# A change to a kernel

A Trainium2 kernel in Tile. Each change is traced through the code before it is run; then its result is given, and at the end why.

## The inputs

From the reference program:

~~~python
D_MODEL = 1024
BATCH = 1
SEQ = 512
DEPTH = 1
CHUNK = 64
CONV_CH = D_MODEL
CONV_WIDTH = 31
SG_WIDTH = D_MODEL
SG_HEADS = 8
SG_HEAD_DIM = SG_WIDTH // SG_HEADS
SG_BLOCK = 128
N_GROUPS = 4
EXPERTS_PER_GROUP = 8
N_EXPERTS = N_GROUPS * EXPERTS_PER_GROUP
TOP_K = 2
D_EXPERT = D_MODEL // 2
EXPERT_BLOCK = 256
IN_COLS = 2 * CONV_CH + 2 * SG_WIDTH + 2 * D_MODEL
EPS = 1e-6
DEPTH_2 = 2
N_META = 16
MIX_WIDTH = D_MODEL
ATTN_WIDTH = MIX_WIDTH // 2
CONV_WIDTH_2 = MIX_WIDTH - ATTN_WIDTH
HEAD_DIM = 64
N_Q_HEADS = ATTN_WIDTH // HEAD_DIM
N_KV_HEADS = 2
GROUP = N_Q_HEADS // N_KV_HEADS
KV_WIDTH = N_KV_HEADS * HEAD_DIM
CONV_GROUPS = 8
CONV_K = 3
WINDOW = 128
BLOCK = 128
LEAD_PAD = BLOCK - N_META
ROPE_THETA = 500000.0
ROT_DIM = HEAD_DIM // 4
D_FF = 4 * D_MODEL
IN_WIDTH = ATTN_WIDTH + 2 * KV_WIDTH + 3 * CONV_WIDTH_2
_drawn_inputs = setup_inputs
def setup_inputs(seed=0):
    out = dict(first_inputs(seed))
    for name, value in second_inputs(seed + 1).items():
        if name != "x":
            out[name + "_2"] = value
    return out
def setup_inputs(seed=0):
    import zlib
    import numpy as np
    out = dict(_drawn_inputs(seed))
    spreads = {}
    factors = {'sg_ln_g': 8.712,
     'b_sg': 18.482,
     'b_router_group': 50.854,
     'b_router_expert': 31.675,
     'sinks_2': 8.0,
     'conv_b': 3.312,
     'conv_ln_g': 5.864,
     'conv_ln_b': 6.898,
     'b_conv_out': 2.813,
     'sg_ln_b': 23.046,
     'b_sg_out': 3.339,
     'b_out': 3.79,
     'norm_ffn_g': 5.009}
    for name, (base, spread) in spreads.items():
        noise = np.random.default_rng([zlib.crc32(name.encode()), seed]).standard_normal(out[name].shape)
        drawn = base * np.exp(spread * noise) if base else spread * noise
        out[name] = __import__('jax').numpy.asarray(drawn.astype(out[name].dtype))
    for name, factor in factors.items():
        out[name] = (out[name] * factor).astype(out[name].dtype)
    return out
~~~

## The kernel

This version passes the check below. Parts that the changes do not touch are left out, as marked.

~~~python
from collections import deque
from contextlib import ExitStack
import numpy as np
import concourse.bacc as _bacc
import concourse.bass as bass
import concourse.tile as tile
from concourse import mybir
from concourse.bass import ds
from concourse.bass_utils import run_bass_kernel_spmd
F32 = mybir.dt.float32
F32R = mybir.dt.float32r
BF16 = mybir.dt.bfloat16
# ... lines 13 to 15 left out
AX = mybir.AxisListType
PSUM = bass.MemoryType.PSUM
D = 1024
KC = 8
T = 512
# ... lines 21 to 23 left out
UNIT = 1024
NE = 32
NSTAT = 2
NHEAVY = 6
KEY = 1024
NLIGHT = 8
EARLY = 3
# ... lines 31 to 39 stand in the diff
CKS = 39
PARTS = 5
COMB = 18
CWAIT = 3
GWAIT = 2
# ... lines 45 to 51 stand in the diff
        "end": (4, 8, 10, 15, 18, 21, 1, 4, 5),
    },
    {
        "conv": (7, 14, 15, 15, 24, 24, 1, 4, 5), "mlp": (4, 8, 11, 11, 18, 20, 1, 4, 5),
# ... lines 56 to 58 left out
SLOTS = (
    {
        "norm": 40, "rows": 49, "rest": 50, "keys": 54, "q0": 59, "q1": 59, "vrows": 61, "q2": 65, "q3": 70,
# ... lines 62 to 84 left out
        self.at, n = {}, 0
# ... lines 86 to 90 left out
    ("g_mix", 8), ("b_a1", 8), ("b_a2", 8), ("b_u", 8), ("b_ga", 8), ("b_gb", 8),
    ("conv_b", 8), ("cln_g", 8), ("cln_b", 8), ("b_co", 8), ("b_so", 8), ("b_out", 8),
    ("g_ffn", 8), ("g_fin", 8), ("g_sg", 8), ("conv_w", 8 * TAPS),
# ... lines 94 to 100 stand in the diff
    def __init__(self, nc, raw, parts, ahead):
        self.nc, self.raw, self.parts, self.ahead = nc, raw, parts, ahead
        self.todo, self.ready, self.split = deque(), deque(), 0
        self.late, self.loaded, self.lag = deque(), deque(), False
        self.n, self.spare = 0, {}
    def plan(self, *sources):
        self.todo.extend((s, True) for s in sources)
    def plan_raw(self, *sources):
        self.todo.extend((s, False) for s in sources)
# ... lines 110 to 116 left out
        hi = self.parts.tile([128, UNIT], F32R, tag="whi", name="whi")
        lo = self.parts.tile([128, UNIT], F32R, tag="wlo", name="wlo")
# ... lines 119 to 128 left out
    def begin(self, n, parts):
        src, m = [self.todo.popleft()[0] for _ in range(n)], UNIT // parts
        w = [self.raw.tile([128, UNIT], F32, tag="raw", name="raw") for _ in range(n)]
        for _ in range(n):
            self.ready.append((self.parts.tile([128, UNIT], F32R, tag="whi", name="whi"),
                               self.parts.tile([128, UNIT], F32R, tag="wlo", name="wlo")))
            self.split += 1
        pieces = [(i, slice(j * m, j * m + m)) for j in range(parts) for i in range(n)]
        self.cuts = deque((w[i], self.ready[i], s) for i, s in pieces)
        return [lambda i=i, s=s: self.nc.sync.dma_start(w[i][:, s], src[i][:, s]) for i, s in pieces]
    def cut(self, n):
        for _ in range(n):
            w, (hi, lo), s = self.cuts.popleft()
            self.nc.scalar.activation(hi[:, s], w[:, s], AF.Copy)
            self.nc.vector.tensor_tensor(lo[:, s], w[:, s], hi[:, s].bitcast(F32), op=ALU.subtract)
    def load(self, n):
        while self.todo and len(self.loaded) < n:
            src, cut = self.todo.popleft()
# ... lines 147 to 158 stand in the diff
        if u[1] is not None:
            self.split -= 1
        return u
    def prefetch(self, n):
        while (self.todo or self.loaded) and (not self.ready or self.split < n and len(self.ready) - self.split < 6):
            self._emit()
class Kernel:
    def __init__(self, tc, a, dbg=None):
        self.tc, self.nc, self.a, self.dbg = tc, tc.nc, a, dbg or {}
        self.bg = deque()
# ... lines 169 to 173 left out
        self.nc.vector.tensor_tensor(lo, src, hi.bitcast(F32), op=ALU.subtract)
    def mm3(self, out, whi, wlo, xhi, xlo, first, last):
        mm = self.nc.tensor.matmul
        mm(out, whi, xhi, start=first, stop=False)
        mm(out, whi, xlo, start=False, stop=False)
        mm(out, wlo, xhi, start=False, stop=last)
    def dense(self, ps, x, w=None, ks=range(KC)):
# ... lines 181 to 184 left out
    def mm3x(self, out, shi, slo, whi, wlo, first, last):
        mm = self.nc.tensor.matmul
        mm(out, shi, whi, start=first, stop=False)
        mm(out, shi, wlo, start=False, stop=False)
        mm(out, slo, whi, start=False, stop=last)
# ... lines 190 to 211 left out
        self.nc.tensor.matmul(ps, self.ones, diag, start=True, stop=True)
    def consts(self, pool):
# ... lines 214 to 216 left out
        self.ones = pool.tile([128, 128], F32, name="ones")
# ... lines 218 to 231 left out
    def cst(self, name, n=None):
        o, w = CS.at[name]
        return self.cs[:, o:o + (n or w)]
    def col(self, name, i):
        o, _ = C1.at[name]
        return self.c1[:, o + i:o + i + 1]
    TT = [(i * 128, 128) for i in range(NT)]
    def chunk(self, name, dt=F32):
        return self.ck.tile([128, T], dt, tag="ck", bufs=CKS, name=name)
    def bank(self, name, shape=(128, T)):
        return self.ps.tile(list(shape), F32, tag="bank", bufs=8, name=name)
    def block1(self, x1):
        nc, tc, a, ws = self.nc, self.tc, self.a, self.ws
        chunk, bank, col = self.chunk, self.bank, self.col
        tt, ts, stt, act = nc.vector.tensor_tensor, nc.vector.tensor_scalar, nc.vector.scalar_tensor_tensor, nc.scalar.activation
        mm = nc.tensor.matmul
        bg, lanes, due, state = deque(), deque(), [], {"credit": 0.0}
# ... lines 249 to 270 left out
        held = []
# ... lines 272 to 279 left out
        def later(steps, f):
            due.append([steps, f])
# ... lines 282 to 287 left out
        def products(ps, x, ahead=4):
# ... lines 289 to 295 left out
        with ExitStack() as es:
            rp = es.enter_context(tc.tile_pool(name="rp1", bufs=1, side="right", reuse_waits="tile"))
# ... lines 298 to 338 left out
                act(rp.tile([128, 1], F32, name="early"), self.eps, AF.Sigmoid)
# ... lines 340 to 465 left out
                            return bass.AP(tensor=a["rows"].tensor, offset=a["rows"].offset + i * D + h * T, ap=[[0, n], [1, T]])
# ... lines 467 to 513 left out
            def sg_bias():
                for h in range(2):
                    pw = bank("pw")
# ... lines 517 to 519 left out
            def sg_rows(i):
                pw = bank("pw")
# ... lines 522 to 545 left out
            def head(h):
# ... lines 547 to 589 left out
            def conv_out(c, p):
                stt(ga[c], p, col("b_co", c), ga[c], op0=ALU.add, op1=ALU.mult)
                tt(mixb[c], mixb[c], ga[c], op=ALU.add)
                mix.append((chunk("mh", F32R), chunk("ml", F32R)))
                self.split(*mix[c], mixb[c])
            p = [bank("p") for _ in range(3)]
# ... lines 596 to 600 left out
                conv_out(c, p[c])
        return mix
    def mixed(self, x1, mix, rp, rt):
# ... lines 604 to 609 stand in the diff
            nc.sync.dma_start(x[c], self.a["xT"][c])
        acc, hg = self.chunk("acc"), [None] * KC
        tok = rt.tile([128, NT, D], F32, name="tok")
        pl = [self.bank("pl") for _ in range(NT)]
        def tokens(c):
# ... lines 615 to 617 left out
            p = self.bank("pt")
# ... lines 619 to 621 left out
        early = [self.bank("p") for _ in range(2)]
# ... lines 623 to 643 left out
                nc.scalar.activation(rp.tile([128, 1], F32, name="warm"), self.eps, AF.Sqrt)
        tokens(KC - 1)
        return acc, tok, pl
    def warm(self, n, bank=None):
        p = (bank or self.bank)("warm")
        for _ in range(n):
            self.nc.tensor.matmul(p.rearrange("p (a b) -> p a b", a=4), self.ones_b,
                                  self.ones_b[:, None, :].to_broadcast([128, 4, 128]), start=True, stop=True)
    def router(self, acc, tok, pl, rp):
        nc, a = self.nc, self.a
        V, tt = nc.vector, nc.vector.tensor_tensor
        def new(name, *shape, dt=F32, pool=None):
            return (pool or rp).tile([128] + list(shape), dt, name=name)
        def keep(name, *shape, dt=F32):
            return new(name, *shape, dt=dt, pool=self.cp)
        def first(name, vals, m, iota, n):
            e = new(name + "_e", NT, n)
            tt(e, vals, m[:, :, None].to_broadcast([128, NT, n]), op=ALU.is_equal)
            io = iota[:, None, :].to_broadcast([128, NT, n])
            tt(e, e, io, op=ALU.mult)
            i = new(name + "_i", NT)
            V.tensor_reduce(i, e, op=ALU.min, axis=AX.X)
# ... lines 666 to 674 stand in the diff
        for t in range(NT):
            V.scalar_tensor_tensor(L[:, t], pl[t][:, :n], r[:, t:t + 1], br, op0=ALU.mult, op1=ALU.add)
        hh, hl = [[None] * 2 for _ in range(NT)], [[None] * 2 for _ in range(NT)]
        for h in range(2):
            for t in range(NT):
                hh[t][h] = self.chunk("hh", F32R)
                nc.scalar.activation(hh[t][h], tok[:, t, h * 512:h * 512 + 512], AF.Copy, scale=r[:, t:t + 1])
        self.hh, self.hl = hh, hl
        def lower(h):
            for t in range(NT):
                hl[t][h] = self.chunk("hl", F32R)
# ... lines 686 to 689 left out
        V.tensor_reduce(gm, gl, op=ALU.max, axis=AX.X)
# ... lines 691 to 695 left out
        e8 = new("e8", NT, 8)
        V.tensor_reduce(e8, m4.rearrange("p t g e -> p t e g"), op=ALU.add, axis=AX.X)
        v1, v2 = new("v1", NT), new("v2", NT)
        V.tensor_reduce(v1, e8, op=ALU.max, axis=AX.X)
        o1 = first("e1", e8, v1, self.cst("e8"), 8)
        V.scalar_tensor_tensor(e8, o1, -3.0e38, e8, op0=ALU.mult, op1=ALU.add)
        V.tensor_reduce(v2, e8, op=ALU.max, axis=AX.X)
        o2 = first("e2", e8, v2, self.cst("e8"), 8)
        A = []
# ... lines 705 to 708 left out
        A = [t.rearrange("p t g e -> p t (g e)") for t in A]
        As, Ab = new("As", NT, NE), new("Ab", NT, NE, dt=BF16)
        tt(Ab, A[0], A[1], op=ALU.add)
        tt(As, A[0], A[1], op=ALU.add)
# ... lines 713 to 722 left out
        cum, cnt = new("cum", NT, NE), new("cnt", NE)
        V.tensor_copy(cum, pk[:, :NT * NE].rearrange("p (t e) -> p t e", e=NE))
        self.rw = rw = keep("rw", NT, 64)
        V.scalar_tensor_tensor(rw[:, :, 0:NE], cum, 1.0, As, op0=ALU.add, op1=ALU.mult)
# ... lines 727 to 735 stand in the diff
            nc.scalar.activation(gd, gd, AF.Exp)
            nc.scalar.activation(ex, ex, AF.Exp)
            tt(gd[:, :, 0:1], gd[:, :, 0:1], gd[:, :, 1:2], op=ALU.add)
            tt(gd[:, :, 2:3], gd[:, :, 2:3], gd[:, :, 3:4], op=ALU.add)
            gs = new("gs", NT)
            tt(gs[:, :, None], gd[:, :, 0:1], gd[:, :, 2:3], op=ALU.add)
            V.scalar_tensor_tensor(w[0], ex, 1.0, gs, op0=ALU.add, op1=ALU.mult)
            V.reciprocal(w[0], w[0])
            tt(w[1], ex, w[0], op=ALU.mult)
            tt(tw, A[0], w[0][:, :, None].to_broadcast([128, NT, NE]), op=ALU.mult)
# ... lines 746 to 770 stand in the diff
                nc.tensor.transpose(pq[:64, t * 128:(t + 1) * 128], rw[:, t], self.ident)
            rwT = self.chunk("rwT")
            nc.scalar.activation(rwT[:64], pq[:64], AF.Copy)
            self.rwT = rwT
        def placed():
            pp = self.bank("pp")
            for t in range(NT):
                nc.tensor.matmul(pp[:, t * 64:(t + 1) * 64], self.rwT[:64, t * 128:(t + 1) * 128], perm[:64],
# ... lines 779 to 783 left out
        def keys():
# ... lines 785 to 787 left out
            V.scalar_tensor_tensor(junk, cnt, 1.0, self.cst("eye32"), op0=ALU.mult, op1=ALU.mult, accum_out=cc)
            tt(kc, cum, pk_[:, None, :].to_broadcast([128, NT, NE]), op=ALU.add)
            for i in range(2):
                tt(tw, A[i], kc, op=ALU.mult)
                k = keep(f"key{i}", NT)
                V.tensor_reduce(k, tw, op=ALU.add, axis=AX.X)
                self.key.append(k)
            for i in range(2):
                kd.append(self.chunk("kd"))
                self.diag(kd[i], self.key[i], self.TT)
        def keys_rows(i):
            pb, kb = self.bank("pb"), self.chunk("keyb")
# ... lines 800 to 807 stand in the diff
            over, self.nov, self.oov = new("over", NE), keep("nov", NE), keep("oov", NE)
            tt(over, pn[:, :NE], self.cst("cap"), op=ALU.subtract)
            V.tensor_scalar(self.nov, over, 0.0, None, op0=ALU.is_gt)
            for i in range(1, 4):
                V.scalar_tensor_tensor(self.nov, over, float(128 * i), self.nov, op0=ALU.is_gt, op1=ALU.add)
            self.ntot = keep("ntot", 1, dt=I32)
            with nc.allow_low_precision(reason="a small count"):
                V.tensor_reduce(self.ntot, self.nov, op=ALU.add, axis=AX.X)
        def starts(i):
            g = self.chunk("gt").rearrange("p (a b) -> p a b", b=NE)
            tt(g, self.cst("iota32")[:, None, :].to_broadcast([128, 16, NE]),
               self.cst("iota32")[:, i * 16:i * 16 + 16, None].to_broadcast([128, 16, NE]), op=ALU.is_lt)
            tt(g, g, self.nov[:, None, :].to_broadcast([128, 16, NE]), op=ALU.mult)
            V.tensor_reduce(self.oov[:, i * 16:i * 16 + 16], g, op=ALU.add, axis=AX.X)
# ... lines 822 to 853 stand in the diff
                        out.append(due.pop(0))
                due = [("down", g, b, k) for k in range(4)]
        return out + due
    def expert_units(self):
        we, nc = self.a["we"], self.nc
        state = {}
        def src(p, j):
            def get():
                if p < NSTAT:
                    return we[p, j]
                if p not in state:
                    state[p] = nc.sync.value_load(self.eoi[0:1, p:p + 1], min_val=0, max_val=NE - 1)
# ... lines 866 to 880 stand in the diff
        P = []
# ... lines 882 to 894 stand in the diff
    def gather(self, g, *cs):
        blocks, P = self.groups[g], self.onehot[g]
        n = 128 * len(blocks)
        pg = [self.bank("pg") for _ in cs]
        for s, src in enumerate((self.hh, self.hl)):
            for p, c in zip(pg, cs):
                for t in range(NT):
                    self.nc.tensor.matmul(p[:, :n], src[t][c // 4][:, (c % 4) * 128:(c % 4) * 128 + 128],
                                          P[t], start=s == t == 0, stop=s == 1 and t == NT - 1)
        for p, c in zip(pg, cs):
            self.nc.scalar.activation(self.gathered(g, c), p[:, :n], AF.Copy)
    def gathered(self, g, c):
        n = 128 * len(self.groups[g])
        k = T // n
        return self.xg[g][c // k][:, c % k * n:c % k * n + n]
    def experts(self, x1, rp, rest):
        nc, ws = self.nc, self.ws
# ... lines 912 to 928 stand in the diff
        acc = {}
# ... lines 930 to 945 stand in the diff
            V.tensor_copy(us, acc["gu"][1])
            return gs, us
        def hidden(g, b, gs, us):
            pt = [self.bank("gT"), self.bank("uT")]
            for src, dst in zip((gs, us), pt):
                for f in range(4):
                    s = slice(f * 128, f * 128 + 128)
                    nc.tensor.transpose(dst[:, s], src[:, s], self.ident)
            h = hs[g, b] = self.chunk("hs")
            nc.scalar.activation(h, pt[0], AF.Silu)
            V.tensor_tensor(h, h, pt[1], op=ALU.mult)
# ... lines 957 to 985 stand in the diff
            else:
                both = [rp.tile([128, UNIT], F32R, tag="y", bufs=6, name="y") for _ in range(2)]
            for h in range(2):
                yh, yl = (t[:, h * T:h * T + T] for t in both)
                nc.scalar.activation(yh, py[h], AF.Copy, scale=wc)
                V.scalar_tensor_tensor(yl, py[h], wc, yh.bitcast(F32), op0=ALU.mult, op1=ALU.subtract)
                ys.append((yh, yl))
            return ys, pt
        def combine(batch, c, bank=self.bank):
            pc = bank("pc")
            last = len(batch) - 1
# ... lines 997 to 1002 left out
        class Spread:
            def __init__(self):
                self.pieces, self.left, self.credit = deque(), 1, 0.0
            def put(self, pieces, slots, wait):
                self.pieces.extend(pieces)
                self.left, self.credit, self.wait = slots, 0.0, wait
            def slot(self, n=1):
                if self.pieces:
                    self.left -= n
                    self.wait -= n
                    if self.wait < 0:
                        self.credit += n * len(self.pieces) / max(self.left + n, 1)
                        self.run(int(self.credit + 1e-6))
            def run(self, n):
                for _ in range(min(n, len(self.pieces))):
                    self.credit -= 1
                    self.pieces.popleft()()
        gathers, combines = Spread(), Spread()
        def slot(n=1):
            gathers.slot(n)
            combines.slot(n)
        def later(batch):
# ... lines 1025 to 1057 stand in the diff
                    ahead = steps.index(("gu", g + 1, 0, 0)) - i
                    gathers.put([lambda g=g, c=c: self.gather(g + 1, c) for c in range(KC)]
                                + [lambda g=g: setup_weights(g + 1)], ahead - 1, GWAIT if g else 0)
# ... lines 1061 to 1071 stand in the diff
        tt, ts, stt = V.tensor_tensor, V.tensor_scalar, V.scalar_tensor_tensor
        ctr = rp.tile([128, 1], F32, name="ctr")
        V.memset(ctr, 0.0)
        n = nc.values_load(self.ntot[0:1, 0:1], min_val=0, max_val=NE + 16)
        with tc.For_i(0, n, 1):
            def new(name, *shape, dt=F32):
                return rp.tile([128] + list(shape), dt, name=name)
            d, m, kk = new("od", NE), new("om", NE), new("ok", NE)
            ts(d, self.oov, ctr, -1.0, op0=ALU.subtract, op1=ALU.mult)
            tt(m, self.nov, d, op=ALU.is_gt)
            stt(m, d, 0.0, m, op0=ALU.is_ge, op1=ALU.mult)
            stt(kk, self.cst("iota32"), float(KEY), self.cst("cap"), op0=ALU.mult, op1=ALU.add)
            stt(kk, d, 128.0, kk, op0=ALU.mult, op1=ALU.add)
            key, ef, ei = new("okey", 1), new("oef", 1), new("oei", 1, dt=I32)
            stt(kk, kk, 1.0, m, op0=ALU.mult, op1=ALU.mult, accum_out=key)
            stt(m, m, 1.0, self.eo, op0=ALU.mult, op1=ALU.mult, accum_out=ef)
# ... lines 1088 to 1096 stand in the diff
                w0, w1 = (self.wts[i][:, t:t + 1] for i in range(2))
                ts(P[:, s], io, k0, None, op0=ALU.is_equal)
                stt(P[:, s], io, k1, P[:, s], op0=ALU.is_equal, op1=ALU.add)
                ts(Pw[:, s], io, k0, w0, op0=ALU.is_equal, op1=ALU.mult)
                ts(Pt[:, s], io, k1, w1, op0=ALU.is_equal, op1=ALU.mult)
            tt(Pw, Pw, Pt, op=ALU.add)
            pw = self.bank("pw")
            for t in range(NT):
                mm(pw[:, 0:1], Pw[:, t * 128:t * 128 + 128], self.ones[:, 0:1], start=t == 0, stop=t == NT - 1)
            wc = new("owc", 1)
            V.tensor_copy(wc, pw[:, 0:1])
            xs = []
            for q in range(2):
                p = self.bank("pg")
                for j in range(4):
                    o = p[:, j * 128:j * 128 + 128]
                    for t in range(NT):
# ... lines 1114 to 1124 stand in the diff
                for h in range(2):
                    c = 2 * (j // 2) + h
                    mm(pgu[j % 2], xs[c // 4][:, (c % 4) * 128:(c % 4) * 128 + 128], weights(j, h),
# ... lines 1128 to 1139 stand in the diff
            for k in range(4):
                for h in range(2):
# ... lines 1142 to 1151 stand in the diff
                pc = self.bank("pc")
                mm(pc, ys[c // 4][:, (c % 4) * 128:(c % 4) * 128 + 128], PT, start=True, stop=True)
                tt(x1[c], x1[c], pc, op=ALU.add)
    NM = 16
    N2 = 528
    MID = 272
# ... lines 1158 to 1160 left out
    def pair(self, name):
        return self.p2.tile([128, 2, 512], F32, tag="mm", bufs=3, name=name)
# ... lines 1163 to 1175 left out
    def products(self, units, outs, x, hook=None, order=range(KC)):
        mm = self.nc.tensor.matmul
# ... lines 1178 to 1185 left out
    def parts(self, ps, meta):
# ... lines 1187 to 1190 left out
    def dense2(self, x, meta=True, hook=None):
        u, ps = self.ws.get(), self.pair("p")
        self.products([u], [self.parts(ps, meta)], x, hook)
        return self.whole(ps, meta)
    class Maker:
        def __init__(self, order, *stages):
            self.order, self.stages, self.n = list(order), stages, 0
        def step(self):
# ... lines 1199 to 1206 left out
    def leave(self, x, meta, evac, chain, make, at):
        us, ps = [self.ws.get(2) for _ in range(3)], [self.pair("p") for _ in range(3)]
# ... lines 1209 to 1227 left out
    def enter(self, x, meta, chain, makers, evac, at, order=range(KC)):
        us, ps = [self.ws.get(2 - i) for i in range(3)], [self.pair("p") for _ in range(3)]
# ... lines 1230 to 1248 left out
    class Chain:
        def __init__(self, k, mean, meta, cols=None):
            self.k, self.mean, self.meta, self.cols = k, mean, meta, cols
            self.acc = [k.c2.tile([128, k.MID], F32, tag="acc", bufs=4, name="acc") for _ in range(2)]
# ... lines 1253 to 1308 left out
                t = k.c2.tile([128, 4], F32, tag="pw", bufs=4, name="pw")
# ... lines 1310 to 1320 left out
                t = [k.c2.tile([128, 4], F32, tag="pw", bufs=4, name="pw") for _ in range(2)]
# ... lines 1322 to 1330 left out
        o, _ = C2.at[name]
# ... lines 1332 to 1339 left out
    def block2(self, h, left, out):
        nc, a = self.nc, self.a
        V = nc.vector
        tt, ts, stt = V.tensor_tensor, V.tensor_scalar, V.scalar_tensor_tensor
# ... lines 1344 to 1361 left out
        of, op = C1.at["g_fin"][0], C2.at["pre"][0]
# ... lines 1363 to 1397 left out
        us, ps = [self.ws.get(2 - i) for i in range(3)], [self.pair("p") for _ in range(3)]
        self.products(us, [self.parts(p, True) for p in ps], aa, first)
        early = []
# ... lines 1401 to 1439 left out
        for l in range(2):
# ... lines 1441 to 1559 left out
            def tile(t):
                u = Tile()
                u.nq, u.q0 = 128, NM + t * 128
                u.k0 = 0 if t == 0 else u.q0 - 128
                u.ncol = 144 if t == 0 else 256
                u.m0 = 256 - u.ncol
                own = vtok[:, t * 128:t * 128 + 128]
                if t == 0:
                    u.blocks = [(0, NM, vmeta), (NM, 128, own)]
                else:
                    u.blocks = [(0, 128, vtok[:, t * 128 - 128:t * 128]), (128, 128, own)]
                return u
# ... lines 1572 to 1692 left out
            sq, hid, ff = Chain(mean, meta), [], []
            early = []
# ... lines 1695 to 1698 left out
            pw = None
            for qt in range(4):
# ... lines 1701 to 1707 left out
                else:
                    hid = []
# ... lines 1710 to 1717 left out
                for c in range(KC if qt < 3 else 5):
# ... lines 1719 to 1727 left out
                    if qt == 2 and c == 0:
                        pw = sq.powers()
# ... lines 1730 to 1737 left out
            if last:
                def put(make):
                    def out_(hf):
                        order, normed, plus = make(hf)
# ... lines 1742 to 1752 left out
            else:
                aa, early = [None] * KC, []
# ... lines 1755 to 1775 left out
def rope_consts():
    d = np.arange(128) % 64
    pos = np.arange(528, dtype=np.float32)
    inv = np.power(np.float32(500000.0), -np.arange(0, 16, 2, dtype=np.float32) / np.float32(16)).astype(np.float32)
    ang = (pos[None, :] * inv[d % 8][:, None]).astype(np.float32).astype(np.float64)
    on = (d < 16)[:, None]
# ... lines 1782 to 1789 left out
    ok = np.where(j < 128, j > q, j - 128 <= q)
    return tab, rot, np.where(ok, 0.0, -1.0e30).astype(np.float32)
def shape_consts():
    p, rows = np.arange(128), lambda v: np.broadcast_to(np.asarray(v), (128, len(v)))
    e = np.arange(NE)
    v = {
        "ident": p[:, None] == p, "tri": p[:, None] < p, "ii": p[:, None] % 64 == np.arange(64),
        "eye32": p[:, None] % 32 == e,
        "iota64": rows(np.arange(64)), "iota128": rows(p), "iota32": rows(e),
        "g4": rows(np.arange(4) - 4), "e8": rows(np.arange(8) - 8),
# ... lines 1800 to 1806 stand in the diff
    f = lambda n: np.asarray(i[n], dtype=np.float32)
    w_in, b_in = f("w_in")[0], f("b_in")[0]
    blocks = [w_in[:, j * D:(j + 1) * D] for j in range(6)]
    bb = [b_in[j * D:(j + 1) * D] for j in range(6)]
    cols = lambda v: v.reshape(-1, 128).T
    o = {}
    o["xT"] = np.ascontiguousarray(f("x")[0].T.reshape(KC, 128, T))
# ... lines 1814 to 1853 left out
        c2.append(np.concatenate([v[n] for n in C2.at], axis=1))
# ... lines 1855 to 1865 left out
def body(tc, a):
    nc = tc.nc
    with ExitStack() as es:
# ... lines 1869 to 1871 left out
        parts = es.enter_context(tc.tile_pool(name="parts", bufs=PARTS))
        es.enter_context(tc.manual_schedule())
        k.consts(cp)
        k.ws = Stream(nc, raw, parts, 3)
        k.ws.plan(*[a["w1"][i] for i in range(a["w1"].shape[0])])
        k.expert_units()
        k.ws.plan(*[a["w2"][i] for i in range(a["w2"].shape[0])])
# ... lines 1879 to 1883 left out
        with ExitStack() as e1:
            k.ck = e1.enter_context(tc.tile_pool(name="ck", bufs=1))
            k.ps = e1.enter_context(tc.tile_pool(name="ps", bufs=1, space=PSUM))
            mix = k.block1(x2)
# ... lines 1888 to 1893 stand in the diff
                    left = k.experts(x2, rp, rest)
        k.c2 = es.enter_context(tc.tile_pool(name="c2", bufs=1, reuse_waits="tile"))
        k.p2 = es.enter_context(tc.tile_pool(name="p2", bufs=1, space=PSUM, reuse_waits="tile"))
        k.block2(h, left, a["out"])
def kernel(**inputs):
    arrays = pack(inputs)
    nc = _bacc.Bacc("TRN2", target_bir_lowering=False, num_devices=1)
    a = {n: nc.dram_tensor(f"in_{n}", v.shape, F32, kind="ExternalInput").ap() for n, v in arrays.items()}
    a["out"] = nc.dram_tensor("out_0", [KC, 128, T], F32, kind="ExternalOutput").ap()
# ... lines 1903 to 1906 left out
~~~

## The check

Each version is built for the chip and then run in the instruction-level simulator with its race detector on. The run must end, and the outputs must be finite and agree with the reference within bounds. A version can fail by a data race, a semaphore race, a deadlock, NaN or inf, wrong values, a read of memory that it has not written, or a refusal by the build. The simulator fills memory that was never written with NaN and refuses most reads of bytes that still belong to an earlier tile. Tile gives a tile its slot at its first write; tiles of one tag take their slots in the order in which the code first writes them, while other ready work may be reordered; a deadlock over slots is found when the kernel is built.

## Change 1, to the kernel above

~~~diff
--- before.py
+++ after.py
@@ -31,9 +31,12 @@
 STEP = 0.66
 LATE = 2
 LOAD = 5
+NCH = 6
 EXTRA = 6
 RING = 18
 TAIL = 8
+AHEAD = 14
+OVER = 3
 RST = 10
 POS = (1, 3, 4)
 RAW = 8
@@ -45,7 +48,7 @@
 FIRST = 4
 NFIN = 2
 SQL = 3
-ORDER = ("QH", "LH", "QH", "LH", "QH", "LH", "QL")
+ORDER = ("MH",) * 6 + ("MM",)
 TURNS = (
     {
         "conv": (4, 12, 15, 16, 24, 24, 2, 4, 8), "mlp": (6, 10, 12, 15, 14, 24, 1, 4, 6),
@@ -94,7 +97,7 @@
 ])
 CS = Cols([
     ("ident", 128), ("tri", 128), ("ii", 64), ("eye32", 32), ("iota64", 64), ("iota128", 128), ("iota32", 32),
-    ("g4", 4), ("e8", 8), ("sort", 32), ("cap", 32), ("off", 1), ("pid", 1), ("p64", 1), ("p32", 1),
+    ("g4", 4), ("e8", 8), ("sort", 32), ("cap", 32), ("off", 1), ("pid", 1), ("p64", 1), ("p3", 1),
 ])
 C2 = Cols([("pre", 8), ("post", 8), ("mpre", 8), ("mpost", 8), ("ag", 4), ("cg", 4), ("cw", 12)])
 class Stream:
@@ -147,12 +150,18 @@
             new = self.spare.get(self.n)
             w = new() if new else self.raw.tile([128, UNIT], F32, tag="raw", name="raw")
             self.n += 1
-            self.nc.sync.dma_start(w, src() if callable(src) else src)
+            s = src() if callable(src) else src
+            if isinstance(w, list):
+                for i, t in enumerate(w):
+                    self.nc.sync.dma_start(t, s[:, i * T:i * T + T])
+            else:
+                self.nc.sync.dma_start(w, s)
             self.loaded.append((w, cut))
     def take(self):
         if not self.ready:
             self._emit()
-        return self.ready.popleft()[0]
+        w = self.ready.popleft()[0]
+        return w if isinstance(w, list) else [w[:, :T], w[:, T:]]
     def get(self, ahead=None):
         self.prefetch(1 + (self.ahead if ahead is None else ahead))
         u = self.ready.popleft()
@@ -604,6 +613,8 @@
         nc = self.nc
         wr = rp.tile([128, KC, 4 + NE], F32, name="wr")
         nc.sync.dma_start(wr, self.a["wr"])
+        self.br, br = rp.tile([128, 4 + NE], F32, name="br"), self.a["br"]
+        nc.sync.dma_start(self.br, bass.AP(tensor=br.tensor, offset=br.offset, ap=[[0, 128], [1, 4 + NE]]))
         x = []
         for c in range(KC):
             x.append(self.chunk("x0"))
@@ -666,9 +677,7 @@
             o = new(name + "_o", NT, n)
             tt(o, io, i[:, :, None].to_broadcast([128, NT, n]), op=ALU.is_equal)
             return o
-        n = 4 + NE
-        br = new("br", n)
-        nc.sync.dma_start(br, bass.AP(tensor=a["br"].tensor, offset=a["br"].offset, ap=[[0, 128], [1, n]]))
+        n, br = 4 + NE, self.br
         pr, r = self.bank("pr"), new("r", NT)
         self.rstd_cols(pr, r, self.TT, acc, self.mean[:, :1])
         L = new("L", NT, n)
@@ -727,9 +736,8 @@
         V.tensor_scalar(rw[:, :, 0:NE], rw[:, :, 0:NE], -1.0, None, op0=ALU.add)
         V.tensor_copy(cnt, pn[:, :NE])
         tw, junk = new("tw", NT, NE), new("junk", NE)
-        pos, perm = new("pos", NE), new("perm", 64)
+        pos, perm, pc = new("pos", NE), new("perm", 64), new("pc", 1)
         w = self.wts = [keep("w1", NT), keep("w2", NT)]
-        gt = [self.chunk("gt") for _ in range(2)]
         def weights():
             ex = new("ex", NT)
             tt(ex, v2, v1, op=ALU.subtract)
@@ -746,25 +754,25 @@
             tt(rw[:, :, NE:], A[1], w[1][:, :, None].to_broadcast([128, NT, NE]), op=ALU.mult)
             tt(rw[:, :, NE:], rw[:, :, NE:], tw, op=ALU.add)
         def order():
-            ck = new("ck", NE)
+            ck, own = new("ck", NE), new("own", 1)
             V.scalar_tensor_tensor(ck, cnt, float(NE), self.cst("sort"), op0=ALU.mult, op1=ALU.add)
-            for i in range(2):
-                g = gt[i].rearrange("p (a b) -> p a b", b=NE)
-                tt(g, ck[:, None, :].to_broadcast([128, 16, NE]),
-                   ck[:, i * 16:i * 16 + 16, None].to_broadcast([128, 16, NE]), op=ALU.is_gt)
-                V.tensor_reduce(pos[:, i * 16:i * 16 + 16], g, op=ALU.add, axis=AX.X)
-            pc = new("pc", 1)
-            V.scalar_tensor_tensor(junk, pos, 1.0, self.cst("eye32"), op0=ALU.mult, op1=ALU.mult, accum_out=pc)
-            V.tensor_scalar(pc, pc, self.cst("off"), None, op0=ALU.add)
-            V.tensor_scalar(perm, self.cst("iota64"), pc, None, op0=ALU.is_equal)
+            V.scalar_tensor_tensor(junk, ck, 1.0, self.cst("eye32"), op0=ALU.mult, op1=ALU.mult, accum_out=own)
+            V.scalar_tensor_tensor(junk, ck, own, self.ones[:, :NE], op0=ALU.is_gt, op1=ALU.mult, accum_out=pc)
+            po = new("po_", 1)
+            V.tensor_scalar(po, pc, self.cst("off"), None, op0=ALU.add)
+            V.tensor_scalar(perm, self.cst("iota64"), po, None, op0=ALU.is_equal)
         def order_pe():
-            weights()
             po = self.bank("po")
             nc.tensor.matmul(po[:, :NE], self.cst("pid")[:NE].to_broadcast([NE, 128]), perm[:NE, :NE],
                              start=True, stop=True)
+            nc.tensor.matmul(po[:, NE:2 * NE], pc[:NE].to_broadcast([NE, 128]), self.cst("eye32")[:NE],
+                             start=True, stop=True)
+            return po
+        def order_end(po):
             self.eo, self.eoi = keep("eo", NE), keep("eoi", NE, dt=I32)
             V.tensor_copy(self.eoi, po[:, :NE])
             V.tensor_copy(self.eo, po[:, :NE])
+            V.tensor_copy(pos, po[:, NE:2 * NE])
         def rows():
             pq = self.bank("pq")
             for t in range(NT):
@@ -800,8 +808,6 @@
             nc.tensor.matmul(pb, self.ones, kd[i], start=True, stop=True)
             nc.scalar.activation(kb, pb, AF.Copy)
             self.keyb.append(kb)
-        def pause():
-            pass
         def overs():
             pn = self.bank("pn")
             nc.tensor.matmul(pn[:, :NE], cc[:NE].to_broadcast([NE, 128]), perm[:NE, :NE], start=True, stop=True)
@@ -822,32 +828,35 @@
         def begin():
             self.xg, self.onehot = {}, {}
             self.setup(0)
-            self.warm(8)
+            self.warm(12)
+            order()
             lower(0)
+            self.gather(0, 0, 1, 2, 3)
+            po = order_pe()
             lower(1)
-            self.gather(0, 0, 1, 2, 3)
-            order()
+            order_end(po)
             self.gather(0, 4, 5)
             self.gather(0, 6, 7)
-        return begin, [order_pe, rows, placed, keys, pause, pause, lambda: keys_rows(0), lambda: keys_rows(1), overs, lambda: starts(0), lambda: starts(1)]
+        return begin, ([weights, rows, placed, keys], [lambda: keys_rows(0), lambda: keys_rows(1)],
+                       [overs, lambda: starts(0), lambda: starts(1)])
     @staticmethod
     def places():
         o = NSTAT + NHEAVY
         left = {
-            "H": [[p] for p in range(NSTAT, o)],
-            "L": [[p, p + 1] for p in range(o, o + NLIGHT, 2)],
-            "Q": [list(range(p, p + 4)) for p in range(o + NLIGHT, NE, 4)],
+            "H": [[(p, 0, 128)] for p in range(NSTAT, o)],
+            "M": [[(p, 0, 64), (p + NLIGHT, 64, 32), (p + 2 * NLIGHT, 96, 32)] for p in range(o, o + NLIGHT)],
         }
-        groups = [[list(range(NSTAT))]]
+        groups = [[[(p, 64 * p, 64) for p in range(NSTAT)]]]
         for pair in ORDER:
             groups.append([left[x].pop(0) for x in pair])
         assert not any(left.values())
         return groups
     @staticmethod
     def steps(groups):
-        out, due = [], []
+        out = [("gu", 0, 0, i) for i in range(8)] + [("down", 0, 0, k) for k in range(4)]
+        due = []
         for g, blocks in enumerate(groups):
-            for b in range(len(blocks)):
+            for b in range(len(blocks) if g else 0):
                 for i in range(8):
                     out.append(("gu", g, b, i))
                     while due and i >= FIRST + (7 - FIRST) * (4 - len(due)) // 4:
@@ -866,15 +875,22 @@
                 return we[ds(state[p], 1), j].rearrange("o p n -> (o p) n")
             return get
         groups = self.groups = self.places()
-        for kind, g, b, j in self.steps(groups):
-            self.ws.plan_raw(*[src(p, j + 8 * (kind == "down")) for p in groups[g][b]])
-        first = self.a["w1"].shape[0] - 2
+        steps = [[src(p, j + 8 * (kind == "down")) for p, _, _ in groups[g][b]] for kind, g, b, j in self.steps(groups)]
+        head, steps = sum(steps[:12], []), steps[12:]
+        self.ws.plan_raw(*head[16:], *head[NCH:16], *head[:NCH])
+        for units in steps:
+            self.ws.plan_raw(*units)
+        first, n = self.a["w1"].shape[0] - 2, len(head)
         for e in range(12 * NE - TAIL):
-            i = e if e < RING else (e - EXTRA) % RING
-            if e in range(RING, RING + EXTRA) or i < RAW:
-                continue
-            tag = ("whi", "wlo")[(i - RAW) % 2]
-            self.ws.spare[first + e] = lambda tag=tag: self.ws.parts.tile([128, UNIT], F32, tag=tag, name="ew")
+            i = (e - n - EXTRA) % RING if e >= n + EXTRA else (e + RING - RAW) % RING if e < RING else None
+            if i is not None and i < RING - RAW:
+                tag = ("whi", "wlo")[i % 2]
+                self.ws.spare[first + e] = lambda tag=tag: self.ws.parts.tile([128, UNIT], F32, tag=tag, name="ew")
+        for e in range(RING, n):
+            self.ws.spare[first + e] = lambda: [self.chunk("cw") for _ in range(2)]
+    def preload(self):
+        u = [self.ws.take() for _ in range(12 * NSTAT)]
+        self.head = deque(u[-NCH:] + u[8:-NCH] + u[:8])
     def setup(self, g):
         blocks, table = self.groups[g], self.rwp if g else self.rw
         nb = len(blocks)
@@ -882,13 +898,16 @@
         for i in range(2):
             pt = self.chunk("P", F32R)[:, :2 * nb * 128].rearrange("p (t n) -> p t n", t=2)
             for b, ps in enumerate(blocks):
-                n = len(ps)
-                m = 128 // n
-                io = self.cst("iota128", m)
-                self.nc.vector.tensor_tensor(
-                    pt[:, :, b * 128:b * 128 + 128].rearrange("p t (q j) -> p t q j", q=n),
-                    io[:, None, None, :].to_broadcast([128, 2, n, m]),
-                    table[:, 2 * i:2 * i + 2, ps[0]:ps[0] + n, None].to_broadcast([128, 2, n, m]), op=ALU.is_equal)
+                for m in sorted({m for _, _, m in ps}):
+                    own = [(p, o) for p, o, n in ps if n == m]
+                    n, p, o = len(own), own[0][0], b * 128 + own[0][1]
+                    step = own[1][0] - p if n > 1 else 1
+                    io = self.cst("iota128", m)
+                    self.nc.vector.tensor_tensor(
+                        pt[:, :, o:o + n * m].rearrange("p t (q j) -> p t q j", q=n),
+                        io[:, None, None, :].to_broadcast([128, 2, n, m]),
+                        table[:, 2 * i:2 * i + 2, p:p + (n - 1) * step + 1:step, None].to_broadcast([128, 2, n, m]),
+                        op=ALU.is_equal)
             P += [pt[:, 0], pt[:, 1]]
         self.xg[g] = [self.chunk("xg") for _ in range(2 * nb)]
         self.onehot[g] = P
@@ -912,17 +931,16 @@
         V, mm = nc.vector, nc.tensor.matmul
         groups, xg, onehot = self.groups, self.xg, self.onehot
         wsl, hs = {}, {}
-        first = self.a["w1"].shape[0] - 2 + RING
+        first = self.a["w1"].shape[0] - 2 + 12 * NSTAT
         for i in range(EXTRA):
             ws.spare[first + i] = lambda: rp.tile([128, UNIT], F32, tag="y", bufs=6, name="spare")
         def setup_weights(g):
             table = self.rwp if g else self.rw
             pw = self.bank("pw")
             for b, ps in enumerate(groups[g]):
-                m = 128 // len(ps)
-                for q, p in enumerate(ps):
+                for p, o, m in ps:
                     for t in range(NT):
-                        mm(pw[q * m:q * m + m, b:b + 1], onehot[g][t][:, b * 128 + q * m:b * 128 + q * m + m].bitcast(F32),
+                        mm(pw[o:o + m, b:b + 1], onehot[g][t][:, b * 128 + o:b * 128 + o + m].bitcast(F32),
                            table[:, t, NE + p:NE + p + 1], start=t == 0, stop=t == NT - 1)
             wsl[g] = rp.tile([128, 2], F32, tag="wsl", bufs=4, name="wsl")
             V.tensor_copy(wsl[g][:, :len(groups[g])], pw[:, :len(groups[g])])
@@ -930,16 +948,14 @@
         def gu(g, b, j):
             if j == 0:
                 acc["gu"] = self.bank("gate"), self.bank("up")
-            n = len(groups[g][b])
-            m = 128 // n
-            w = [ws.take() for _ in range(n)]
+            ps = groups[g][b]
+            w = [ws.take() if g else self.head.popleft() for _ in ps]
             po = acc["gu"][j % 2]
             for kk in range(2):
                 c = 2 * (j // 2) + kk
                 x = self.gathered(g, c)[:, b * 128:b * 128 + 128]
-                for q in range(n):
-                    mm(po[q * m:q * m + m], x[:, q * m:q * m + m], w[q][:, kk * 512:kk * 512 + 512],
-                       start=c == 0, stop=c == KC - 1)
+                for (_, o, m), u in zip(ps, w):
+                    mm(po[o:o + m], x[:, o:o + m], u[kk], start=c == 0, stop=c == KC - 1)
         def gu_end():
             gs, us = self.chunk("gs"), self.chunk("us")
             nc.scalar.activation(gs, acc["gu"][0], AF.Copy)
@@ -957,29 +973,27 @@
         def to_tokens(g, b, final):
             ps = groups[g][b]
             base = rp.tile([128, 1], F32, tag="base", bufs=2, name="base")
-            V.tensor_scalar(base, self.cst({1: "pid", 2: "p64", 4: "p32"}[len(ps)]), float(ps[0] * KEY), None, op0=ALU.add)
+            V.tensor_scalar(base, self.cst({1: "pid", 2: "p64", 3: "p3"}[len(ps)]), float(ps[0][0] * KEY), None, op0=ALU.add)
             pt = ws.parts.tile([128, UNIT], F32R, tag="whi", name="PT")[:, :T] if final else self.chunk("PT", F32R)
             V.tensor_scalar(pt, self.keyb[0], base, None, op0=ALU.is_equal)
             V.scalar_tensor_tensor(pt, self.keyb[1], base, pt.bitcast(F32), op0=ALU.is_equal, op1=ALU.add)
             return pt
         def down(g, b, k, final):
-            n = len(groups[g][b])
-            m = 128 // n
+            ps = groups[g][b]
             if k == 0:
-                acc["y"] = to_tokens(g, b, final), [self.bank("y0"), self.bank("y1")]
-            pt, py = acc["y"]
-            w = [ws.take() for _ in range(n)]
+                acc["y"] = [self.bank("y0"), self.bank("y1")]
+            py = acc["y"]
+            w = [ws.take() if g else self.head.popleft() for _ in ps]
             if final and k == 0:
                 ws.load(LOAD)
             if final and k == 3:
                 ws.prefetch(LATE)
             for h in range(2):
-                for q in range(n):
+                for q, ((_, o, m), u) in enumerate(zip(ps, w)):
                     i = (h + q) % 2
-                    mm(py[i][q * m:q * m + m], hs[g, b][:, k * 128 + q * m:k * 128 + q * m + m], w[q][:, i * 512:i * 512 + 512],
-                       start=k == 0, stop=k == 3)
+                    mm(py[i][o:o + m], hs[g, b][:, k * 128 + o:k * 128 + o + m], u[i], start=k == 0, stop=k == 3)
         def down_end(g, b, final):
-            pt, py = acc["y"]
+            pt, py = to_tokens(g, b, final), acc["y"]
             ys, wc = [], wsl[g][:, b:b + 1]
             if final:
                 both = [ws.parts.tile([128, UNIT], F32R, tag=n, name="y") for n in ("whi", "wlo")]
@@ -1025,33 +1039,40 @@
             if batch:
                 combines.run(99)
                 combines.put([lambda c=c: combine(batch, c) for c in range(KC)], COMB, CWAIT)
+        early, keyrows, rest = rest
+        early = dict(zip((1, 3, 4, 5, 7), early + [lambda: setup_weights(0)]))
         rest = deque(rest)
         batch, prev = [], None
-        rest.insert(8, lambda: setup_weights(0))
         steps = self.steps(groups)
         for i, (kind, g, b, j) in enumerate(steps):
             if kind == "down":
                 final = i >= len(steps) - 4
                 if final and j == 0:
-                    later(batch)
-                    batch = []
                     combines.run(len(combines.pieces) - 5)
                     hidden(*prev)
-                    combines.run(len(combines.pieces) - 3)
+                if not g and j == 0:
+                    gathers.run(2)
+                    hidden(*prev)
+                    gathers.run(2)
+                    prev = None
                 down(g, b, j, final)
-                slot()
+                if final:
+                    combines.run(2)
+                else:
+                    slot()
+                if not g and j < 2:
+                    keyrows[j]()
                 if j == 3:
                     batch.append(down_end(g, b, final))
                     if final:
                         combines.run(99)
                         self.warm(WARM1)
-                        self.overflow(x1, rp)
                         return [lambda bank, c=c: combine(batch, c, bank) for c in range(KC)]
                     if len(batch) == 2:
                         later(batch)
                         batch = []
                 continue
-            if b == 0 and j == (0 if g else POS[2] + 1):
+            if b == 0 and j == (0 if g else 5):
                 gathers.run(99)
                 if g + 1 < len(groups):
                     self.setup(g + 1)
@@ -1061,11 +1082,17 @@
             gu(g, b, j)
             if j == 1 and prev:
                 hidden(*prev)
-            if rest and (j > 1 if g else j in POS or j > POS[2]):
+            if not g and j in early:
+                early[j]()
+            if g and rest and j > 1:
                 rest.popleft()()
             slot()
             if j == 7:
                 prev = (g, b) + gu_end()
+                if (g, b) == (OVER, len(groups[g]) - 1):
+                    gathers.run(99)
+                    ws.load(AHEAD)
+                    self.overflow(x1, rp)
     def overflow(self, x1, rp):
         nc, tc = self.nc, self.tc
         V, mm = nc.vector, nc.tensor.matmul
@@ -1088,9 +1115,10 @@
             V.tensor_copy(ei, ef)
             ts(ctr, ctr, 1.0, None, op0=ALU.add)
             e = nc.sync.value_load(ei[0:1, 0:1], min_val=0, max_val=NE - 1)
-            io = self.chunk("oio")[:, :128]
+            buf = [self.chunk("o") for _ in range(6)]
+            io = buf[0][:, :128]
             ts(io, self.cst("iota128"), key, None, op0=ALU.add)
-            P, Pw, Pt = self.chunk("oP"), self.chunk("oPw"), self.chunk("oPt")
+            P, Pw, Pt = buf[1:4]
             for t in range(NT):
                 s = slice(t * 128, t * 128 + 128)
                 k0, k1 = (self.key[i][:, t:t + 1] for i in range(2))
@@ -1114,11 +1142,11 @@
                         for i, src in enumerate((self.hh, self.hl)):
                             mm(o, src[t][q][:, j * 128:j * 128 + 128].bitcast(F32), P[:, t * 128:t * 128 + 128],
                                start=t + i == 0, stop=t + i == NT)
-                xs.append(self.chunk("ox"))
+                xs.append(buf[4 + q])
                 V.tensor_copy(xs[q], p)
             pgu = [self.bank("gate"), self.bank("up")]
             def weights(j, h):
-                w = self.chunk("ow")
+                w = buf[(0, 2, 3)[(2 * j + h) % 3]]
                 nc.sync.dma_start(w, self.a["we"][ds(e, 1), j].rearrange("o p n -> (o p) n")[:, h * 512:h * 512 + 512])
                 return w
             for j in range(8):
@@ -1128,12 +1156,12 @@
                        start=c == 0, stop=c == KC - 1)
             gus, pT = [], []
             for i in range(2):
-                gus.append(self.chunk("ogu"))
+                gus.append(buf[(1, 4)[i]])
                 V.tensor_copy(gus[i], pgu[i])
                 pT.append(self.bank("oT"))
                 for f in range(4):
                     mm(pT[i][:, f * 128:f * 128 + 128], gus[i][:, f * 128:f * 128 + 128], self.ident, start=True, stop=True)
-            hid = self.chunk("oh")
+            hid = buf[5]
             nc.scalar.activation(hid, pT[0], AF.Silu)
             tt(hid, hid, pT[1], op=ALU.mult)
             py = [self.bank("y0"), self.bank("y1")]
@@ -1142,10 +1170,10 @@
                     mm(py[h], hid[:, k * 128:k * 128 + 128], weights(8 + k, h), start=k == 0, stop=k == 3)
             base = new("obase", 1)
             ts(base, self.cst("pid"), key, None, op0=ALU.add)
-            PT = self.chunk("oPT")
+            PT = buf[1]
             ts(PT, self.keyb[0], base, None, op0=ALU.is_equal)
             stt(PT, self.keyb[1], base, PT, op0=ALU.is_equal, op1=ALU.add)
-            ys = [self.chunk("oy") for _ in range(2)]
+            ys = [buf[4], buf[0]]
             for h in range(2):
                 ts(ys[h], py[h], wc, None, op0=ALU.mult)
             for c in range(KC):
@@ -1800,7 +1828,7 @@
         "sort": rows(NE - 1 - e + np.where(e < NSTAT, (NSTAT - e) * 2 ** 17, 0)),
         "cap": rows(np.select([e < NSTAT, e < NSTAT + NHEAVY, e < NSTAT + NHEAVY + NLIGHT], [64, 128, 64], 32)),
         "off": np.where((p >= 32) & (p < 64), 32, 0)[:, None], "pid": p[:, None], "p64": p[:, None] % 64 + KEY * (p[:, None] // 64),
-        "p32": p[:, None] % 32 + KEY * (p[:, None] // 32),
+        "p3": np.where(p < 64, p, p % 32 + KEY * np.where(p < 96, 8, 16))[:, None],
     }
     return np.concatenate([v[n] for n in CS.at], axis=1).astype(np.float32)
 def pack(i):
@@ -1888,6 +1916,7 @@
             with tc.tile_pool(name="rs", bufs=1, side="right", reuse_waits="tile") as rs:
                 with tc.tile_pool(name="rt", bufs=1, side="right", reuse_waits="tile") as rt:
                     acc, tok, pl = k.mixed(x2, mix, rs, rt)
+                    k.preload()
                     begin, rest = k.router(acc, tok, pl, rs)
                     begin()
                 with tc.tile_pool(name="rp", bufs=1, side="right", reuse_waits="tile") as rp:
~~~

### Trace

1. Hunks in order.
- Constants NCH, AHEAD, OVER, and `ORDER = ("MH",) * 6 + ("MM",)`.
- Column `p32` becomes `p3`.
- `load` accepts a list of two half tiles; `take` returns two halves.
- `br` is loaded in `mixed`.
- The `gt` chunks go; `order` ranks through `own`/`pc`; `po` holds two products; `order_end` is new.
- `begin` is reordered and `rest` becomes three lists.
- `places` and `steps` use (p, offset, size); group 0 comes first, whole.
- Head units are planned in permuted order, with new `spare` indices and `preload`.
- `setup`, `setup_weights`, `gu`, `down` use the triples; `to_tokens` moves to `down_end`.
- The driver loop changes; `overflow` runs after group 3's last gu and uses six chunks.

2. Does the order cover the experts? H has p=2..7 (6 blocks). M has p=8..15 (8 blocks), each with p+8 and p+16, so 16..31. ORDER pops 6 M and 6 H, then 2 M, and the assert on `left` holds. Caps are 64 for 0,1; 128 for 2..7; 64 for 8..15; 32 above. Those are exactly the sizes in the triples.

3. Is the head permutation undone? `steps[:12]` gives 2 units each, 24 in all. The planned order is head[16:24], head[6:16], head[0:6]. In `preload`, `u[-6:]` is head[0:6], `u[8:-6]` is head[6:16], `u[:8]` is head[16:24]. The deque is head[0..23] in order. In `steps`, group 0 has `range(0)`, and `due` is set only inside the b loop, so group 0 is not repeated.

4. Slots of the units. e=0..7 gives i=10..17: raw, 8 tiles. e=8..17 gives i=0..9: five whi and five wlo, which is PARTS. e=18..23 gives two chunks each, 12 chunks. e=24..29 are the y spares, set in `experts` at `shape[0] - 2 + 24`. e=30 gives i=0, whi, whose earlier holders are head[6:16], consumed in gu steps 3..7. e=40..47 are raw, freed by group 0's down. The body of `_emit` is left out; how many units it loads per call, hence whether `preload` touches a unit past 24 before `eoi` exists, cannot be read. The separate `load(LOAD)` and `load(AHEAD)` calls suggest it does not run far ahead.

5. Can the y tag block itself? Group 0's `down_end` writes two y tiles before any take of e=24, and they live until the combine after down(1,0). Then e=24..27 take the remaining four of six slots. e=28 needs a release. Block (1,0) is M, three units per step: e=24..26 are read by gu(1,0,0), whose matmuls depend on nothing later. Their slots come back through the free pool, so e=28 and e=29 proceed. The tag is tight but has no cycle.

6. Chunks, 39 slots. At `begin`: cw 12, hh 8, hl 8, P 2, xg 2 make 32. The cw tiles are head[0:6] and are read in gu j=0,1,2. `rows` (j=3) adds rwT, `setup(1)` (j=5) adds 6 and `keys` 2, after those 12 are released. In a middle group: hh/hl 16, keyb 2, xg 4+4, P 2, gs/us/hs 3, PT up to 4 make 35.

7. At the overflow point (3,1,7): hh/hl 16, keyb 2, xg[4] 4, P 2, gs/us 2, PT of the pending pair 2 make 28; six `o` chunks make 34. `gathers.run(99)` has finished group 4's gather, and `gu_end` evacuates gate and up, so no bank carries a partial sum into the loop. `load(14)` fits the 18 slot ring, since every earlier unit's matmuls are already issued. Are `nov`, `oov`, `ntot` written? `rest` pops overs, starts 0, starts 1 at group 1, j=2,3,4. Yes.

8. Reuse of `buf` inside the loop. io=0, P=1, Pw=2, Pt=3, xs=4,5. Weights rotate over 0,2,3, whose contents were last read by the one-hot builds and the `pw` matmuls. gus go to 1 and 4 after all pgu products; P is dead after the xs gathers. hid=5 comes after xs[1]'s last read. PT=1 comes after the oT transposes of gus[0]. ys=4,0: 4 was gus[1], transposed; 0 was a weight tile read by the py matmuls. Tile tracks each such write after read, so no value is overwritten before its last reader.

9. Ranking. `own[p]` is ck[p%32] by eye32, and `pc` counts ck > own, the same comparison as the removed 16 by 32 one. The `po` product gives out[m,n] = sum_k pc[k]·eye[k,n] = pc[n]. Two start=True products share a bank on different columns; the Trainium skill's PSUM page says the start clears bits and not data, and neither group accumulates further. `pos` is written in `order_end`, before `placed` and `keys`. Values stay below 2^24.

10. One-hot building. For M at p=8: size 32 has n=2, p=16, step 8, slice 16:25:8, two columns, at offset b*128+64; size 64 has slice 8:9:1. For p=15 the slice ends at 32, inside the position half. Group 0: slice 0:2:1. Operands have four dims or fewer. `p3`: rows 64..95 hold p%32+8·KEY and rows 96..127 p%32+16·KEY, plus ps[0][0]·KEY: the same experts as the triples.

11. Accumulation with uneven slots. Outputs are 0:64, 64:96, 96:128, hence quadrants {0,1}, {2}, {3}. The skill's PSUM page makes zero regions bank × quadrant, so the three interleaved start flags do not clear one another. In `down`, i=(h+q)%2 with q=0..2 gives each q both halves.

12. Order in group 0. weights j=1, rows j=3, placed j=4, setup(1) at j=5 before gu, keys j=5, setup_weights(0) j=7, which reads `rw` columns written at j=1. keys_rows run at down j=0,1; `to_tokens` reads `keyb` at j=3. `hidden` runs at down j=0, and `prev = None` prevents a second call. In `begin`, gather(0, 0..3) needs only `hl[t][0]` from `lower(0)`; columns 4..7 follow `lower(1)`.

13. The end. down_ends number 1+14; the 14th completes a pair, so dropping `later(batch)` finds batch empty. Four times `run(2)` and `run(99)` empty the combines. Whi then needs two prefetched tiles, PT and y: four of five, with e=372..375 released by k=1. In raw, e=376..383 reuse the slots of 364..371, whose readers are earlier steps.

14. Registers of `value_load` now live across the loop: group 3's M experts and the few prefetched ones. That is a handful on sync; no printed line gives a limit. The `br` read follows its earlier DMA into `self.br` in the same pool.

15. Weighing: no fault was found in indices, slots, flags or order. The riskiest new access is the y tag with group 0's results held ahead of six spares, closed by gu(1,0,0) reading and freeing e=24..26. What remains is the unseen `_emit` and the mid-stream dynamic loop. The forecast is a pass.

Verdict before the run: it passes the check (chance of passing: 77 in 100).

### Result

The version passed the check. It also gave the right result on a Trainium2 chip.

## Why change 1 passed

A near version deadlocked:

~~~text
DeadlockException: Deadlock detected!
Tile oio_5291 (needed by I-5255, BassTileLoopBlock from kernel.py::1103) is waiting for a slot of tag 'ck' of pool 'ck' (bufs=39); only 26 of that tag's slots are held (by PT_5016, PT_5222, gs_5235, hh_3442, hh_3444, hh_3446, hh_3448, hh_3450, hh_3452, hh_3454, hh_3456, hl_3589, hl_3591, hl_3593, hl_3595, hl_3640, hl_3642, hl_3644, hl_3646, keyb_3907, keyb_3915, us_5236, xg_4796, xg_4797, xg_4798, xg_4799), but this control-flow block can't start until as many are free as its body uses.
If the tiles on a line above must be live at the same time, raise bufs= for their tag or give some of them another tag.
[cut]
~~~

From that version to this one (the hunks that bear on the fault; one other is left out):

~~~diff
--- before.py
+++ after.py
@@ -1116,7 +1116,8 @@
             ts(ctr, ctr, 1.0, None, op0=ALU.add)
             e = nc.sync.value_load(ei[0:1, 0:1], min_val=0, max_val=NE - 1)
-            io = self.chunk("oio")[:, :128]
+            buf = [self.chunk("o") for _ in range(6)]
+            io = buf[0][:, :128]
             ts(io, self.cst("iota128"), key, None, op0=ALU.add)
-            P, Pw, Pt = self.chunk("oP"), self.chunk("oPw"), self.chunk("oPt")
+            P, Pw, Pt = buf[1:4]
             for t in range(NT):
                 s = slice(t * 128, t * 128 + 128)
@@ -1142,9 +1143,9 @@
                             mm(o, src[t][q][:, j * 128:j * 128 + 128].bitcast(F32), P[:, t * 128:t * 128 + 128],
                                start=t + i == 0, stop=t + i == NT)
-                xs.append(self.chunk("ox"))
+                xs.append(buf[4 + q])
                 V.tensor_copy(xs[q], p)
             pgu = [self.bank("gate"), self.bank("up")]
             def weights(j, h):
-                w = self.chunk("ow")
+                w = buf[(0, 2, 3)[(2 * j + h) % 3]]
                 nc.sync.dma_start(w, self.a["we"][ds(e, 1), j].rearrange("o p n -> (o p) n")[:, h * 512:h * 512 + 512])
                 return w
@@ -1156,10 +1157,10 @@
             gus, pT = [], []
             for i in range(2):
-                gus.append(self.chunk("ogu"))
+                gus.append(buf[(1, 4)[i]])
                 V.tensor_copy(gus[i], pgu[i])
                 pT.append(self.bank("oT"))
                 for f in range(4):
                     mm(pT[i][:, f * 128:f * 128 + 128], gus[i][:, f * 128:f * 128 + 128], self.ident, start=True, stop=True)
-            hid = self.chunk("oh")
+            hid = buf[5]
             nc.scalar.activation(hid, pT[0], AF.Silu)
             tt(hid, hid, pT[1], op=ALU.mult)
@@ -1170,8 +1171,8 @@
             base = new("obase", 1)
             ts(base, self.cst("pid"), key, None, op0=ALU.add)
-            PT = self.chunk("oPT")
+            PT = buf[1]
             ts(PT, self.keyb[0], base, None, op0=ALU.is_equal)
             stt(PT, self.keyb[1], base, PT, op0=ALU.is_equal, op1=ALU.add)
-            ys = [self.chunk("oy") for _ in range(2)]
+            ys = [buf[4], buf[0]]
             for h in range(2):
                 ts(ys[h], py[h], wc, None, op0=ALU.mult)
~~~

The riskiest place is `self.overflow(x1, rp)`, moved from the end of the experts to `(g, b) == (OVER, len(groups[g]) - 1)`, where tiles of tag "ck" are still live.

As the message puts it, this control-flow block can't start until as many slots are free as its body uses. It lists 26 held: eight hh, eight hl, four xg, two keyb, two PT, gs and us. That leaves 39 - 26 = 13.

`buf = [self.chunk("o") for _ in range(6)]`, with `weights` rotating over `buf[(0, 2, 3)[(2 * j + h) % 3]]`, limits the body to six tiles, and 6 fits in 13.

The near version makes a new chunk per use. Its body calls `chunk` 36 times, 24 of them in `weights`. The message does not print how many slots the block demanded, only that 13 did not suffice.

The kernel before change 1 had the same separate calls and passed. It ran the loop after the last `combines.run(99)`, likely with only the sixteen hh/hl and two keyb held, so 21 free.

Reuse inside `buf` is sound in code order: each tile's last reader is written before its next writer. One other hunk between the two versions is not printed; the message names only "ck".

The trace in hindsight. The forecast was right. Steps 7 and 8 decided it: six chunks fit at the loop, and their reuse is ordered. Step 7 is false where it counts "P 2" as held, and so in its sums "make 28" and "make 34". `gathers.run(99)` has already run `setup_weights(g + 1)`, the last reader of P, so 26 are held, as the message shows, and 32 with `buf`.

Step 7 also never stated that the block needs its slots free before it starts, though its margin covers that.

Step 14 is false in "group 3's M experts". By `ORDER` and `steps`, the M block (3, 0) finishes its down steps at j = 6 of block (3, 1). What is still pending of group 3 at the loop is the down of its H block, one expert; the M experts loaded ahead are group 4's.

Step 4 rested on the left-out `_emit`. Step 5's order, "Then e=24..27 take the remaining four", rested on it too.

The pass settles the doubts over the y tag, prefetch depth and register count for this build.

To carry over. When a dynamic loop moves to a point where more tiles are live, count the slots held there per tag and keep the new tiles of the loop body within the free ones, because by the message the block cannot start while too few are free.
